# A change to a kernel

A Trainium2 kernel in raw Bass. Each change is traced through the code before it is run; then its result is given, and at the end why.

## The inputs

From the reference program:

~~~python
D_MODEL = 1024
BATCH = 1
SEQ = 512
DEPTH = 1
GMLP_WIDTH = 512
GMLP_GROUPS = 4
GMLP_GROUP_DIM = GMLP_WIDTH // GMLP_GROUPS
CHUNK = 128
ATTN_PATTERNS = ((128, 1), (512, 4), (2048, 16))
N_ATTN_GROUPS = len(ATTN_PATTERNS)
HEADS_PER_GROUP = 4
HEAD_DIM = 128
ATTN_GROUP_WIDTH = HEADS_PER_GROUP * HEAD_DIM
ATTN_WIDTH = N_ATTN_GROUPS * ATTN_GROUP_WIDTH
ROPE_DIM = HEAD_DIM // 4
ROPE_THETA = 500000.0
N_BRANCHES = 2
D_FF = 4 * D_MODEL
D_IN = 2 * GMLP_WIDTH + 3 * ATTN_WIDTH + N_BRANCHES * D_MODEL
NORM_EPS = 1e-6
MASK_VALUE = -1e30
DEPTH_2 = 2
CHUNK_2 = 64
N_MIXERS = 4
N_A = len(range(0, DEPTH_2, N_MIXERS))
N_B = len(range(1, DEPTH_2, N_MIXERS))
N_C = len(range(2, DEPTH_2, N_MIXERS))
N_D = len(range(3, DEPTH_2, N_MIXERS))
EPS = 1e-6
Q_BLOCK = 128
MLA_HEADS = 16
MLA_NOPE = 64
MLA_ROPE = 32
MLA_QK = MLA_NOPE + MLA_ROPE
MLA_V = 64
MLA_Q_RANK = 384
MLA_KV_RANK = 256
ROPE_BASE = 10000.0
ML_HEADS = 4
ML_QK = D_MODEL // 8
ML_V = D_MODEL // 4
def setup_inputs(seed=0):
    out = dict(first_inputs(seed))
    for name, value in second_inputs(seed + 1).items():
        if name != "x":
            out[name + "_2"] = value
    return out
def setup_inputs(seed=0):
    import zlib
    import numpy as np
    out = dict(_drawn_inputs(seed))
    spreads = {}
    factors = {'b_gate': 8.0,
     'ln_v_bias': 4.227,
     'norm_mix_2': 4.472,
     'norm_ffn_2': 3.105,
     'mla_q_norm_2': 8.0,
     'mla_kv_norm_2': 8.0,
     'mla_q_gain_2': 8.0,
     'mla_k_gain_2': 8.0,
     'mlstm_head_norm_2': 8.0}
    for name, (base, spread) in spreads.items():
        noise = np.random.default_rng([zlib.crc32(name.encode()), seed]).standard_normal(out[name].shape)
        drawn = base * np.exp(spread * noise) if base else spread * noise
        out[name] = __import__('jax').numpy.asarray(drawn.astype(out[name].dtype))
    for name, factor in factors.items():
        out[name] = (out[name] * factor).astype(out[name].dtype)
    return out
~~~

## The kernel

This version passes the check below. Parts that the changes do not touch are left out, as marked.

~~~python
from contextlib import ExitStack
import concourse.bass as bass
from concourse import mybir
P = 128
S = 512
D = 1024
NT = S // P
KD = D // P
UC = 2048
GW = 512
NG = 3
NH = 4
# ... lines 13 to 18 left out
LH, LQK, LV = 4, 128, 256
CAP = 15.0
EPS = 1e-6
NEG = -1e30
# ... lines 23 to 31 left out
MUL, ADD, SUB, MAXOP, MINOP, BYP = ALU.mult, ALU.add, ALU.subtract, ALU.max, ALU.min, ALU.bypass
class Count:
    def __init__(self, handle):
        self.sem, self.base = handle, 0
    def at(self, n):
        return self.base + n
    def passed(self, n):
        self.base += n
    def copy(self):
        c = Count(self.sem)
        c.base = self.base
        return c
# ... lines 44 to 49 left out
PRODUCTS = {"P1": ("A11", "W", True, 0, 0), "P5": ("S1", "V", True, 1, 1), "P6": ("S2", "W", False, 0, 1),
# ... lines 51 to 59 left out
def plan_units(A):
# ... lines 61 to 63 left out
    def add(groups, *views, side=False, held=0):
        off, pieces, total = 0, [], sum(v.shape[1] * v.shape[2] for v in views)
# ... lines 66 to 71 left out
    at = {}
# ... lines 73 to 97 left out
        at[name] = len(units)
# ... lines 99 to 102 left out
        at[name], chunks[name] = len(units), []
# ... lines 104 to 158 left out
    for _ in range(2):
        add(0, kpn(A["w_in"][0])[:, 0:1, 0:128])
    return units, at, chunks
def build(nc, A, out, stop_after=99):
    with ExitStack() as ctx:
        def sb(name, shape, dt=F32):
            return ctx.enter_context(nc.sbuf_tensor(name, shape, dt))
        def count(name):
            return Count(ctx.enter_context(nc.semaphore(name)))
        units, at, chunks = plan_units(A)
# ... lines 169 to 204 left out
        SCR = sb("scratch", [P, 16384])
        KEYROWS = sb("key_rows", [P, 1024])
        IDENT = sb("ident", [P, P])
        CM = sb("chunk_masks", [P, 2, S])
        MASK = sb("masks", [P, MW], BF16)
        COLS = sb("gain_columns", [P, 10, KD])
        SM = sb("small", [P, 512])
# ... lines 212 to 218 stand in the diff
        MROPES = SM[:, 232:360]
        MGAINS = SM[:, 168:232].rearrange("p (j e) -> p j e", j=2)
        (C_PRE, C_MLP, C_N0, C_F0, C_N1, C_F1, C_HEAD, C_GATE) = range(8)
# ... lines 222 to 235 left out
        ms = count("mean_squares")
        rt = count("roots")
        rs = count("rstd_ready")
        xn = count("normed_tiles")
        tp = count("transposed")
        th = count("T_hi_made")
        tl = count("T_lo_made")
        ev = count("psum_evacuated")
        v1 = count("vector_step")
        resid = count("residual_updated")
        fr = count("relu_made")
        fs = count("square_made")
# ... lines 248 to 252 left out
        sc = count("scores_done")
        smk = count("scores_masked")
        smx = count("score_max_ready")
        pex = count("probs_ready")
        ptr = count("probs_transposed")
        pte = count("probs_T_in_sbuf")
        pvd = count("values_done")
        ond = count("heads_normed")
        rcp = count("denominators_inverted")
        otd = count("heads_transposed")
# ... lines 263 to 286 left out
        drained = count("heads_gated")
        cleared = count("constants_set")
        n_sv = count("norm_squares_beside")
        row_st = count("rows_written_out")
# ... lines 291 to 300 left out
        pre_ld = count("first_gain_rows_landed")
        x1_ld = count("second_tile_landed")
        first_ld = count("first_rows_landed")
# ... lines 304 to 309 stand in the diff
            for off, k, n, view, step in units[u].pieces:
                z = raw(units[u].slot)
                if step == n:
                    slot = z[:, off:off + k * n].rearrange("p (k n) -> p k n", k=k)
                else:
                    slot = z[:, 0:k * step].rearrange("p (k n) -> p k n", k=k)[:, :, off:off + n]
# ... lines 316 to 320 left out
        def split_hi(act, u):
# ... lines 322 to 328 left out
            act.activation(WH[:, u % 2, 0:c], raw(units[u].slot)[:, 0:c], ACT.Copy).then_inc(w_hi, 1)
# ... lines 330 to 336 left out
            def _(sp):
                for u in range(u0, u1):
                    load_unit(sp, u + 2)
        def group_T(pe, u, off, step, kt, bank, srch, srcl, k0=0, width=S, ready=None):
# ... lines 341 to 347 left out
        def group_N(pe, u, off, step, n, kt, out_ap, t, srch, srcl, k0=0, ready=None):
# ... lines 349 to 364 left out
        def norm_halves(which, banks_a, banks_b, part, whole=False, apart=False, behind=False):
            XN = SCR[:, 0:NT * D].rearrange("p (t d) -> p t d", t=NT)
            s0, s1, m0, root, rstd = (SM[:, 432 + i * NT:436 + i * NT] for i in range(5))
# ... lines 368 to 374 left out
            class Steps:
# ... lines 376 to 379 left out
                def last_sum(act, t):
# ... lines 381 to 386 left out
                    act.activation(root[:, t:t + 1], s1[:, t:t + 1], ACT.Sqrt, scale=1.0 / D,
                                   bias=EPSC if whole else m0[:, t:t + 1]).then_inc(rtc.sem, 1)
# ... lines 389 to 464 left out
                def hi_banks(act, h, bs):
                    half = slice(2 * h * P, 2 * h * P + 2 * P)
                    for b in bs:
                        bank = (banks_a, banks_b)[h][b]
# ... lines 469 to 474 left out
                def lo_banks(dve, h, bs):
                    half = slice(2 * h * P, 2 * h * P + 2 * P)
                    for b in bs:
                        bank = (banks_a, banks_b)[h][b]
# ... lines 479 to 506 left out
        def gmlp(block):
            u0 = at["gmlp"]
            ROWS = SCR[:, 16128:16128 + P]
# ... lines 510 to 521 left out
            ve, root, rstd = (SM[:, 80 + 4 * i:84 + 4 * i] for i in range(3))
# ... lines 523 to 558 left out
            def _(pool):
                for t in range(NT):
                    pool.wait_ge(ev.sem, ev.at(t + 1))
                    for c in range(NT):
                        pool.dma_start(VG[t::NT, c, :], VR[32 * c:32 * c + 32, t, :]).then_inc(v_ld.sem, 16)
# ... lines 564 to 726 left out
        def dilated(block, gated, drawn):
            u0 = at["att"]
            gb = groups_total[u0 - 1]
            QK = SCR[:, 0:6144].rearrange("p (b g j s) -> p b g j s", b=2, g=NG, j=2)
            VN = SCR[:, 6144:9216].rearrange("p (b t e) -> p b t e", b=2, t=NT)
            QKW = SCR[:, 0:6144]
            SB = SCR[:, 9216:9728]
            PT = SCR[:, 9728:10240]
# ... lines 735 to 740 left out
            low, den, rden = (SM[:, 36 + 4 * n:40 + 4 * n] for n in range(3))
# ... lines 742 to 744 left out
            NFILL = 10
# ... lines 746 to 765 left out
            tail = []
            @block.sync
            def _(sp):
                sp.dma_start(COS, A["c_cos1"]).then_inc(stage_ld.sem, 16)
                sp.dma_start(SIN, A["c_sin1"]).then_inc(stage_ld.sem, 16)
                for u in range(u0, u0 + 5 * NH + 2):
                    load_unit(sp, u + 2)
            @block.gpsimd
            def _(pool):
                def values_in_row(h):
                    pool.wait_ge(ev.sem, ev.at(NFILL * (h + 1)))
                    if h:
                        pool.wait_ge(pvd.sem, pvd.at(NT * h))
                    for s in range(NT + 1):
                        i0, i1 = max(32 * s - 16, 0), min(32 * s + 16, P)
                        o = 64 if s == 0 else 0
                        pool.dma_start(VS[o:o + NT * (i1 - i0), s, :], VN[i0:i1, h % 2, :, 0:P]).then_inc((nat_v if s < 2 else nat_w).sem, 16)
                pool.wait_ge(gated.sem, gated.at(4))
                pool.memset(VS[0:64, 0, :], 0.0)
                pool.memset(VS[64:P, NT, :], 0.0).then_inc(cleared.sem, 1)
                pool.wait_ge(cleared.sem, cleared.at(1))
                values_in_row(0)
                for h in range(NH):
                    for t in range(NT):
                        pool.wait_ge(ond.sem, ond.at(NT * h + t + 1))
                        pool.dma_start(OS[32 * t:32 * t + 32, 2, :, sent(h)], OS[:, 0, t, sent(h)]).then_inc(nat_o.sem, 16)
                    if h + 1 < NH:
                        values_in_row(h + 1)
# ... lines 794 to 828 left out
                def turn(h, t):
                    i = NT * h + t
                    pe.wait_ge(pex.sem, pex.at(i + 1))
                    if i:
                        pe.wait_ge(pte.sem, pte.at(i))
                    for n2 in range(4):
                        mm = pe.transpose(PS[:, 3, n2 * P:n2 * P + P], SB[:, n2 * P:n2 * P + P], IDENT[:, :])
                    mm.then_inc(ptr.sem, 1)
                def values(h, t):
                    i = NT * h + t
                    if t == 0:
                        pe.wait_ge(ev.sem, ev.at(NFILL * (h + 1)))
                    pe.wait_ge(pte.sem, pte.at(i + 1))
                    if i:
                        pe.wait_ge(ond.sem, ond.at(i))
                    for g in (1, 2):
                        pe.matmul(PS[:, 5, P:2 * P], PT[:, (g + 1) * P:(g + 2) * P], VN[:, h % 2, t, g * P:g * P + P],
                                  start=g == 1, stop=g == 2)
                    if t == 0:
                        pe.wait_ge(nat_v.sem, nat_v.at(16 * 2 * (h + 1)))
                    if t == 1:
                        pe.wait_ge(nat_w.sem, nat_w.at(16 * 3 * (h + 1)))
                    for c in range(2):
                        mm = pe.matmul(PS[:, 5, 0:P], PT[:, c * P:c * P + P], VS[:, t + c, :], start=c == 0, stop=c == 1)
                    mm.then_inc(pvd.sem, 1)
# ... lines 854 to 1038 left out
            def _(sp):
                for u in range(u0 + 2, u0 + 12):
                    load_unit(sp, u + 2)
            @block.tensor
            def _(pe):
                n = 4
                for j in range(2):
                    for q in range(0 if j else 2, 4):
                        u = u0 + 6 * j + q
                        pe.wait_ge(w_lo, u + 1)
                        for c in range(2):
                            if n >= 8:
                                pe.wait_ge(ev.sem, ev.at(n - 8 + 1 if n - 8 < 8 else 8))
                            if n in (16, 20):
                                pe.wait_ge(v1.sem, v1.at(4 if n == 16 else 8))
                            if n == 5:
                                pe.wait_ge(ond.sem, ond.at(0))
                            if n == 6:
                                last_head()
                            if n == 7:
                                pe.wait_ge(attended.sem, attended.at(NH))
                            group_T(pe, u, c * P, 256, KD, n % 8, NTH, NTL)
                            n += 1
                    for b in range(2):
                        u = u0 + 6 * j + 4 + b
                        pe.wait_ge(w_lo, u + 1)
                        if j == 0:
                            pe.wait_ge((gated, attended)[b].sem, (gated.at(4), attended.at(NH))[b])
                        for c in range(4):
                            pe.wait_ge(ev.sem, ev.at(8 * j + 4 * b + c + 1))
                            group_T(pe, u, c * P, 512, 4, n % 8, AH, AL, k0=4 * b)
                            n += 1
            @block.scalar
            def _(act):
                act.wait_ge(ev.sem, ev.at(0))
                for j in range(2):
                    for q in range(4):
                        early = j == 0 and q < 2
                        if j or q == 3:
                            split_hi(act, u0 + 6 * j + q + 1)
                        for c in range(2):
                            n = 16 * j + 2 * q + c
                            act.wait_ge(gemm, gb + n + 1)
                            b, d = q // 2, 2 * (q % 2) + c
                            if j and b:
                                act.wait_ge(v1.sem, v1.at(12))
                            act.activation(SG[:, 2 if b else j, d, :], SG[:, 0, d, :] if early else PS[:, n % 8, :], ACT.Sigmoid,
                                           bias=col(C_GATE + b, 4 * j + d)).then_inc(ev.sem, 1)
                    split_hi(act, u0 + 6 * j + 5)
                    split_hi(act, u0 + 6 * j + 6)
                act.wait_ge(gemm, gb + 24)
                for k in range(KD):
                    act.wait_ge(v1.sem, v1.at(8 + k + 1 if k < 4 else 16 + 2 * (k - 4) + 2))
                    act.activation(NTH[:, k, :], SG[:, k // 4, k % 4, :], ACT.Copy).then_inc(th.sem, 1)
                    if k == KD - 2:
                        split_hi(act, u0 + 13)
# ... lines 1095 to 1140 left out
        def out_product(block, name, gain, banks, nxt, srch, srcl, ready, early, freed, ahead=0):
# ... lines 1142 to 1153 left out
            def _(sp):
                if gain is not None:
                    sp.dma_start(G, gain.to_broadcast([P, D])).then_inc(stage_ld.sem, 16)
                for u in range(u0, u0 + 4):
                    load_unit(sp, u + 2)
# ... lines 1159 to 1382 left out
                def _(pool):
                    pool.wait_ge(stage_ld.sem, stage_in.at(16))
                    for t in (2, 3):
                        pool.wait_ge(acc.sem, acc.at(ended + added[0][t]))
                        pool.tensor_tensor(by_end(TMP, 0, t), acc_half(side(0, t), t), G[:, 512 * side(0, t):512 * side(0, t) + 512], MUL).then_inc(qp.sem, 1)
# ... lines 1388 to 1732 left out
        def mla_down(block, norm, came, banks, banks2):
# ... lines 1734 to 1740 left out
            s0, s1, m0, root, rstd = (SM[:, 472 + 8 * i:480 + 8 * i] for i in range(5))
# ... lines 1742 to 1744 left out
            def _(sp):
                for u in range(u0, u0 + 3):
                    load_unit(sp, u + 2)
            @block.gpsimd
            def _(pool):
                pool.wait_ge(kr_c.sem, kr_c.at(NT))
                pool.wait_ge(tp.sem, tp.at(3))
                for t in range(NT):
                    for c in range(NT):
                        pool.dma_start(KR[t::NT, c, :], KRR[32 * c:32 * c + 32, t, :]).then_inc(kr_ld.sem, 16)
# ... lines 1755 to 1848 left out
        def mla(block, CKV, banks):
            u0 = at["mla"]
            gb = groups_total[u0 - 1]
            NTRI = NT * (NT + 1) // 2
            PT = SCR[:, 0:NTRI * P]
# ... lines 1854 to 1859 left out
            QK = SCR[:, 2688:8832].rearrange("p (b j t h e) -> p b j t h e", b=2, j=2, t=NT, h=4)
            SQ = SCR[:, 8832:10368]
            MV1 = MV + 1
            VN = SCR[:, 10368:10368 + 32 * MV1].rearrange("p (b t h e) -> p b t h e", b=2, t=NT, h=4)
# ... lines 1864 to 1868 left out
            ssum, mean, root, rstd = (SM[:, i * 32:i * 32 + 32] for i in range(4))
            mx = SM[:, 128:132]
            rden = SM[:, 136:144].rearrange("p (b t) -> p b t", b=2)
# ... lines 1872 to 1875 left out
            off = {3: 0, 2: 512, 0: 896, 1: 1024}
            S_AT = {3: (0, 0), 2: (1, 0), 0: (1, 3 * P), 1: (2, 0)}
# ... lines 1878 to 1882 left out
            tail = []
# ... lines 1884 to 1898 left out
            idx = {job: m for m, job in enumerate(order)}
            emptied, turned = [], []
# ... lines 1901 to 1906 left out
            def bank(m):
# ... lines 1908 to 1910 left out
            def _(sp):
                for u in range(u0, u0 + 8):
                    load_unit(sp, u + 2)
            @block.tensor
            def _(pe, ev=ev.copy(), tl=tl.copy(), pex=pex.copy(), a1=a1.copy(), pte=pte.copy(), ond=ond.copy(), fs=fs.copy(), ropes=ropes.copy()):
# ... lines 1916 to 1962 left out
                def turn(n, c):
                    pe.wait_ge(pex.sem, pex.at(4 * n + RAISED[c]))
                    if c == 2:
                        pe.wait_ge(pte.sem, pte.at(2 * n + 1))
                    elif n:
                        pe.wait_ge((pte, a1)[c].sem, (pte.at(2 * n), a1.at(n))[c])
                    for i, (t, j) in enumerate(CHUNKS[c]):
                        mm = pe.transpose(PS[:, 4 if c == 1 else 3, i * P:i * P + P], SB[:, off[t] + j * P:off[t] + j * P + P], IDENT[:, :])
                    mm.then_inc(ptr.sem, 1)
                def values(n):
                    if n:
                        pe.wait_ge(ond.sem, ond.at(n))
                    for t in ORDER:
                        if t == 2:
                            pe.wait_ge(a1.sem, a1.at(n + 1))
                        elif t != 0:
                            pe.wait_ge(pte.sem, pte.at(2 * n + (1 if t == 3 else 2)))
                        for j in range(t + 1):
                            mm = pe.matmul(PS[:, 6, t * MV1:t * MV1 + MV1], PT[:, off[t] + j * P:off[t] + j * P + P],
                                           VN[:, n // 4 % 2, j, n % 4, :], start=j == 0, stop=j == t)
                    mm.then_inc(pvd.sem, 1)
# ... lines 1984 to 2010 left out
            def _(act):
# ... lines 2012 to 2042 left out
                def exps(n):
                    for i, t in enumerate(ORDER):
# ... lines 2045 to 2047 left out
                        act.activation(SB[:, off[t]:off[t] + w], SB[:, off[t]:off[t] + w], ACT.Exp,
                                       bias=nms[:, n % 2, t:t + 1], scale=qs[:, n // 4 % 2, t, n % 4:n % 4 + 1]).then_inc(pex.sem, 1)
# ... lines 2050 to 2106 left out
            def _(pool):
                for g in range(2, 4):
                    pool.wait_ge(xn.sem, xn.at(g + 1))
                    pool.wait_ge(ms.sem, ms.at(3 * g + 1))
                    pool.wait_ge(ev.sem, ev.at(emptied[idx[("kv", g, NT - 1)]]))
                    k = QKB[:, g % 2, 1536:3072]
                    pool.tensor_tensor(SQ, k, k, MUL).then_inc(sq.sem, 1)
            @block.vector
            def _(dve):
# ... lines 2116 to 2159 left out
                def normed(n):
# ... lines 2161 to 2164 left out
                    dve.tensor_tensor(ON[:, :, n % 2 * MV:n % 2 * MV + MV], out[:, :, 0:MV],
                                      rden[:, n % 2, :].unsqueeze(2).to_broadcast([P, NT, MV]), MUL).then_inc(ond.sem, 1)
                def out_lo(pair):
                    m = idx[("out", pair)]
                    dve.wait_ge(ev.sem, ev.at(emptied[m]))
                    dve.tensor_tensor(by_residue(NTL[:, pair, :]), in_order(PS[:, bank(m), :]),
                                      by_residue(NTH[:, pair, :].bitcast(F32)), SUB).then_inc(tl.sem, 1)
                dve.memset(ONES, 1.0).then_inc(cleared.sem, 1)
                split_lo(dve, u0 + 1)
                for k in range(2):
                    dve.wait_ge(th.sem, ckv_hi.at(k + 1))
                    dve.scalar_tensor_tensor(in_place(AL[:, 3 + k, :]), by_tile(PS[:, banks[k], :]), col(C_MISC, 3 + k),
                                             in_place(AH[:, 3 + k, :].bitcast(F32)), MUL, SUB).then_inc(tl.sem, 1)
# ... lines 2178 to 2201 left out
                for n in range(MH):
# ... lines 2203 to 2206 left out
                    dve.wait_ge(ptr.sem, ptr.at(3 * n + 2))
                    if n:
                        dve.wait_ge(pvd.sem, pvd.at(n))
                    dve.tensor_copy(PT[:, 4 * P:8 * P], PS[:, 4, :]).then_inc(a1.sem, 1)
# ... lines 2211 to 2238 left out
            qsc.passed(4); cleared.passed(1)
# ... lines 2240 to 2242 left out
                elif j == 0:
                    pe.wait_ge(made.sem, made.at(MH // 2 - 1))
            return tail, lambda pe, k: pe.wait_ge(made.sem, made.at(k + 1)), freed, (bank(len(order) - 2), bank(len(order) - 1))
# ... lines 2246 to 2267 stand in the diff
            ROWS = (KEYROWS[:, 0:S], KEYROWS[:, S:2 * S], CM[:, 0, :], SCR[:, 15360:15360 + S])
            order = [("f", 0, f) for f in range(4)] + [("v", 0, 0), ("v", 0, 1)] + [("f", 0, f) for f in (4, 5)]
            for h in range(LH):
                more = h + 1 < LH
# ... lines 2272 to 2278 left out
            idx = {job: m for m, job in enumerate(order)}
            bank_of = [2 + job[2] if job[0] == "v" else banks[m] if m < 4 else m % 2 for m, job in enumerate(order[:-2])] + [6, 7]
            emptied = [sum(1 for job in order[:m + 1] if job[0] != "out") for m in range(len(order))]
# ... lines 2282 to 2285 left out
            def _(sp):
                sp.dma_start(WR, A["mlstm_w_if_2"][0].rearrange("(k p) n -> p k n", p=P)).then_inc(stage_ld.sem, 16)
                for c in range(2):
                    sp.dma_start(BI[c], A["mlstm_b_if_2"][0:1, LH * c:LH * c + LH].rearrange("o n -> n o")).then_inc(stage_ld.sem, 16)
                for u in range(u0, u0 + 12):
                    load_unit(sp, u + 2)
# ... lines 2292 to 2303 stand in the diff
                        n = same[-1]
                        if order[n][0] == "out":
                            pe.wait_ge(drained.sem, drained.at(order[n][1] + 1))
                        else:
                            pe.wait_ge(ev.sem, ev.at(emptied[n]))
# ... lines 2309 to 2318 left out
                def job(what):
                    m = idx[what]
                    bank = bank_of[m]
                    freed(m)
                    if what[0] == "f":
# ... lines 2324 to 2326 left out
                        if f // 2 == 1:
                            group_T(pe, u, (f % 2) * KD * P, P, KD, bank, NTH, NTL)
                        else:
                            group_T(pe, u, (f % 2) * P, 256, KD, bank, NTH, NTL)
# ... lines 2331 to 2337 stand in the diff
                                mm = pe.transpose(PS[:, bank, (t % 2) * LV + c * P:(t % 2) * LV + c * P + P],
                                                  VT[:, c, t * P:t * P + P], IDENT[:, :])
                        mm.then_inc(tp.sem, 1)
                    else:
                        k = what[1]
                        pe.wait_ge(xn.sem, xn.at(NT * (k // 2 + 1)))
                        for t in range(NT):
                            mm = pe.transpose(PS[:, bank, t * P:t * P + P], HS[:, k // 2 % 2, t, (k % 2) * P:(k % 2) * P + P], IDENT[:, :])
                        mm.then_inc(otd.sem, 1)
# ... lines 2347 to 2375 stand in the diff
                first_half(1, 0)
                norm.turned(pe, 1)
                pe.wait_ge(w_lo, u0 + 2)
# ... lines 2379 to 2386 left out
                    first_half(f, 1)
                job(("v", 0, 0))
                job(("v", 0, 1))
# ... lines 2390 to 2396 stand in the diff
                pe.wait_ge(v1.sem, v1.at(10))
                for h in range(LH - 1):
# ... lines 2399 to 2405 stand in the diff
                    if h == 0:
                        job(("f", 1, 2))
                    job(("v", h + 1, 0))
# ... lines 2409 to 2412 left out
                    values(h)
                    job(("f", h + 1, 4))
                    job(("f", h + 1, 5))
# ... lines 2416 to 2422 stand in the diff
            def _(act):
                def empty(what):
                    m = idx[what]
                    bank = PS[:, bank_of[m], :]
                    if what[0] == "f":
# ... lines 2428 to 2431 left out
                        if f < 2:
                            act.activation(in_place(VT[:, f, :]), by_tile(bank), ACT.Copy).then_inc(ev.sem, 1)
                        elif f < 4:
                            act.activation(in_place(QK[:, h % 2, f - 2, :]), by_tile(bank), ACT.Copy,
                                           scale=(1.0, float(LQK) ** -0.5)[f - 2]).then_inc(ev.sem, 1)
                        else:
                            act.activation(OGT[:, 2 * h + f - 4, :], bank, ACT.Sigmoid).then_inc(ev.sem, 1)
# ... lines 2439 to 2445 stand in the diff
                split_hi(act, u0 + 1)
                for t in (2, 3):
# ... lines 2448 to 2461 left out
                act.activation(LF, LF, ACT.Exp, scale=-CAP).then_inc(a1.sem, 1)
                act.wait_ge(a1.sem, a1.at(4))
                act.activation(LF, LF, ACT.Ln, bias=1.0).then_inc(a1.sem, 1)
# ... lines 2465 to 2469 left out
                act.wait_ge(gate.sem, gate.at(2))
                act.activation(EM, PS[:, 6, 0:32].rearrange("p (t n) -> p t n", t=NT)[:, :, 4:8], ACT.Exp).then_inc(a1.sem, 1)
# ... lines 2472 to 2494 stand in the diff
                    if more:
                        if h == 0:
# ... lines 2497 to 2504 left out
                    act.wait_ge(ond.sem, ond.at(h + 1))
                    for t in range(NT):
                        if h or t:
                            act.wait_ge(sq.sem, sq.at(4 * h + t))
                        act.activation(JUNK, HS[:, h % 2, t, :], ACT.Square,
                                       accum_out=ssum[:, t:t + 1]).then_inc(sq.sem, 1)
                    act.wait_ge(ms.sem, ms.at(h + 1))
                    act.activation(root, mean, ACT.Sqrt).then_inc(rt.sem, 1)
# ... lines 2513 to 2517 left out
            def _(dve):
                def lo(h, f):
                    split_lo(dve, u0 + 3 * h + f // 2 + 1)
                def drain(k):
                    dve.wait_ge(otd.sem, otd.at(k + 1))
                    dve.scalar_tensor_tensor(by_residue(OT[:, k % 2, :]), in_order(PS[:, bank_of[idx[("out", k)]], :]), col(C_HEAD, k),
                                             by_residue(OGT[:, k, :]), MUL, MUL).then_inc(drained.sem, 1)
                def out_lo(k):
                    dve.wait_ge(th.sem, th.at(k + 1))
                    dve.tensor_tensor(AL[:, k, :], OT[:, k % 2, :], AH[:, k, :].bitcast(F32), SUB).then_inc(tl.sem, 1)
# ... lines 2528 to 2535 left out
                dve.memset(ONE, 1.0).then_inc(c_cast.sem, 1)
                dve.wait_ge(gate.sem, gate.at(1))
                for c, row in enumerate((GI, LF)):
                    dve.tensor_scalar(in_place(row), by_tile(PS[32 * c:32 * c + LH, banks[4], :]), BI[c], None, ADD).then_inc(v1.sem, 1)
                dve.wait_ge(a1.sem, a1.at(2))
                dve.tensor_scalar(GI, GI, CAP, None, MUL).then_inc(v1.sem, 1)
# ... lines 2542 to 2544 left out
                dve.tensor_tensor_scan(NB, ONE, LF, 0.0, MUL, ADD).then_inc(v1.sem, 1)
                dve.wait_ge(v1.sem, v1.at(5))
                dve.tensor_tensor(RA, GI, NB, ADD).then_inc(v1.sem, 1)
                dve.wait_ge(v1.sem, v1.at(6))
                dve.tensor_tensor_scan(RNM, RA, RA, 0.0, MAXOP, MAXOP).then_inc(v1.sem, 1)
                dve.wait_ge(v1.sem, v1.at(7))
                dve.tensor_scalar(RNA, RNM, -1.0, None, MUL).then_inc(v1.sem, 1)
                dve.wait_ge(v1.sem, v1.at(8))
# ... lines 2553 to 2593 stand in the diff
                    if more:
                        lo(h + 1, 2)
                    for i in range(2):
                        if h and more:
# ... lines 2598 to 2606 stand in the diff
                    dve.wait_ge(sq.sem, sq.at(4 * h + 4))
                    dve.tensor_scalar(mean, ssum, 1.0 / LV, EPS, MUL, ADD).then_inc(ms.sem, 1)
                    dve.wait_ge(rt.sem, rt.at(h + 1))
                    dve.reciprocal(rstd, root).then_inc(fr.sem, 1)
                    dve.wait_ge(fr.sem, fr.at(h + 1))
                    for t in range(NT):
                        dve.tensor_scalar(HS[:, h % 2, t, :], HS[:, h % 2, t, :], rstd[:, t:t + 1], None, MUL).then_inc(xn.sem, 1)
                for i in range(2):
                    drain(2 * LH - 2 + i)
                for i in range(2):
                    out_lo(2 * LH - 2 + i)
# ... lines 2618 to 2628 stand in the diff
            return tail, lambda pe, k: pe.wait_ge(made.sem, made.at(k + 1)), freed
        with nc.Block() as block:
            def all_ks(j):
# ... lines 2632 to 2636 left out
            up, dn, turn = bank_sets(banks)
            norm = norm_halves(C_MLP, *turn[0], halves, whole=True)
            early = [(0, range(NT), 0, 4), (1, range(NT), 4, KD)]
# ... lines 2640 to 2645 left out
            up, dn, turn = bank_sets(banks)
            norm = norm_halves(C_F0, *turn[0], halves)
            old = KD - 1
            early = [(0, (0, 1), 0, 4), tail[0:1], (0, (2, 3), 0, 4), tail[1:2], (1, (0, 1), 4, old), tail[2:3], (1, (2, 3), 4, old),
                     (1, range(NT), old, KD)]
            came = out_product(block, "out2", None, banks, norm, NTH, NTL, made, early, freed, ahead=1)
            after = norm_halves(C_N1, *turn[1], by_end)
            came = ffn(block, "ffn2", None, up, dn, norm, came, after, False)
            tail, made, freed = mlstm(block, after, came, (dn[0], dn[1], up[0], up[1], 4))
            banks = ((0, 1, 2, 3), (4, 5, 6, 7))
# ... lines 2656 to 2663 stand in the diff
    import numpy as np
    c = {"c_ident": np.eye(P, dtype=np.float32)}
    i = np.arange(P)[:, None]
    j = np.arange(P)[None, :]
    key = np.arange(2 * P)[None, :] - 64
    apart = key - i
    inside = np.abs(apart) <= RADIUS
    ok = [inside, inside & (key >= 0), inside & (key < P)]
    ok.append(np.abs(j - i) * NT <= RADIUS * DIL[1])
    ok.append((NT * (j - i) % DIL[2] == 0) & (np.abs(j - i) * NT <= RADIUS * DIL[2]))
    c["c_masks"] = np.where(np.concatenate(ok, 1), 0.0, NEG).astype(np.float32)
# ... lines 2675 to 2681 stand in the diff
        e = (e * 2 / np.float32(rotary)) if rotary else e / np.float32(half)
        inv = np.power(np.float64(theta), -e.astype(np.float64)).astype(np.float32)
        return (np.arange(S, dtype=np.float32)[:, None] * inv[None, :]).astype(np.float64)
    a = angles(16, 500000.0, 32)
    a = a.reshape(P, NT, 16).transpose(1, 0, 2).reshape(S, 16)
    cs, sn = np.cos(a).astype(np.float32), np.sin(a).astype(np.float32)
# ... lines 2688 to 2700 left out
def kernel(**inputs):
# ... lines 2702 to 2709 left out
    for name, a in given.items():
        arrays[f"in_{name}_dram"] = a
        views[name] = nc.dram_tensor(f"in_{name}_dram", a.shape, _mybir.dt.from_np(a.dtype), kind="ExternalInput").ap()
    outs = []
    for i, (shape, dtype) in enumerate(_OUTS):
        dt = _mybir.dt.from_np(_np.dtype(dtype))
        outs.append(nc.dram_tensor(f"out_{i}_dram", shape, dt, kind="ExternalOutput").ap())
# ... lines 2717 to 2720 left out
~~~

## The check

Each version is built for the chip and then run in the instruction-level simulator with its race detector on. The run must end, and the outputs must be finite and agree with the reference within bounds. A version can fail by a data race, a semaphore race, a deadlock, NaN or inf, wrong values, a read of memory that it has not written, or a refusal by the build. The simulator fills memory that was never written with NaN and refuses most reads of bytes that still belong to an earlier tile. The race detector takes semaphore waits and drains, with what follows from them, as order. Queue order serves between TensorE's matmuls and transposes, except in the row-tile case below; on another engine it does not order a compute instruction's write after an earlier compute instruction's read, whatever the distance. It also counts as data races, when nothing orders them, two engines on one PSUM bank and 32-partition quadrant, reads included; two matmuls from different row tiles of one tiling mode into one bank and quadrant; and two Pool instructions in which different Q7 cores both read or both write the same 16 partitions, the cores being counted from each operand's start partition. A wait on an engine's compute instruction covers its earlier compute instructions. Most reads of SBUF or PSUM bytes last written under another tensor's name are refused, padding included.

## Change 1, to the kernel above

~~~diff
--- before.py
+++ after.py
@@ -212,7 +212,7 @@
         WFH = sb("gate_weights_hi", [P, KD, 36], F32R)
         WFL = sb("gate_weights_lo", [P, KD, 36], F32R)
         EM = SM[:, 400:416].rearrange("p (t h) -> p t h", t=NT)
-        NACOL = SM[:, 416:432].rearrange("p (t h) -> p t h", t=NT)
+        ACOL = SM[:, 416:432].rearrange("p (t h) -> p t h", t=NT)
         PS = ctx.enter_context(nc.psum_tensor("psum", [P, 8, 512], F32))
         EPSC = SM[:, 162:163]
         GC = SM[0:MQK, 160:162]
@@ -304,6 +304,7 @@
         first_hi = count("first_rows_hi")
         first_lo = count("first_rows_lo")
         hsum = count("hidden_sums")
+        ones = count("value_ones_set")
         def raw(slot):
             return RAW[:, slot, :] if slot < 2 else SCR[:, 8192 + UC * (slot - 2):8192 + UC * (slot - 1)]
         def land(sp, u):
@@ -2246,22 +2247,24 @@
         def mlstm(block, norm, came, banks):
             u0 = at["mlstm"]
             gb = groups_total[u0 - 1]
-            NTRI = NT * (NT + 1) // 2
             HS = SCR[:, 0:2048].rearrange("p (b t e) -> p b t e", b=2, t=NT)
             VT = SCR[:, 2048:3072].rearrange("p (c s) -> p c s", c=2)
             OT = SCR[:, 3072:4096].rearrange("p (b s) -> p b s", b=2)
             OGT = SCR[:, 4096:8192].rearrange("p (k s) -> p k s", k=KD)
             QK = SCR[:, 8192:10240].rearrange("p (b j s) -> p b j s", b=2, j=2)
-            VN = SCR[:, 10240:12288].rearrange("p (b t e) -> p b t e", b=2, t=NT)
-            ZB = SCR[:, 12288:13568]
-            PT = SCR[:, 13568:14848]
-            JUNK = SCR[:, 14848:15104]
-            WR = SCR[:, 15104:15168].rearrange("p (k n) -> p k n", k=KD)
-            BI = (SCR[0:LH, 15168:15169], SCR[32:32 + LH, 15168:15169])
-            GI, LF, NB, RA, RNA, RNM, ONE = (SCR[0:LH, 11264 + 512 * i:11776 + 512 * i] for i in range(7))
-            den, dab, dmx, rden, ssum, mean, root, rstd = (SM[:, 200 + 4 * i:204 + 4 * i] for i in range(8))
-            off = [t * (t + 1) // 2 * P for t in range(NT)]
-            S_AT = {3: (2, 0), 2: (3, 0), 0: (3, 3 * P), 1: (4, 0)}
+            VN = SCR[:, 10240:10240 + 8 * (LV + 1)].rearrange("p (b t e) -> p b t e", b=2, t=NT)
+            ZB = SCR[:, 12296:14856].rearrange("p (b w) -> p b w", b=2)
+            JUNK = SCR[:, 14856:15112]
+            WR = SCR[:, 15112:15176].rearrange("p (k n) -> p k n", k=KD)
+            BI = (SCR[0:LH, 15176:15177], SCR[32:32 + LH, 15176:15177])
+            GI, LF, NB, RA, RNA, RNM, ONE = (SCR[0:LH, 11272 + 512 * i:11784 + 512 * i] for i in range(7))
+            DEN = PS[:, 4:8, LV:LV + 1].rearrange("p t e -> p (t e)")
+            dab, dmx, rden, ssum, mean, root, rstd = (SM[:, 200 + 4 * i:204 + 4 * i] for i in range(7))
+            S_AT = {0: (2, 0, 0), 1: (3, 0, 4 * P), 3: (3, 3 * P, 7 * P), 2: (4, 0, 8 * P)}
+            def place(h, j):
+                b, c, o = S_AT[j]
+                w = S - j * P
+                return PS[:, b, c:c + w], ZB[:, h % 2, o:o + w], w
             res_in, added_in = came
             tail = []
             ROWS_OUT = nc.dram_tensor("gate_rows_dram", [LH, S], F32, kind="Internal").ap()
@@ -2292,12 +2295,15 @@
             @block.gpsimd
             def _(pool):
                 pool.wait_ge(v1.sem, v1.at(6))
-                pool.dma_start(ROWS_OUT, RA).then_inc(row_st.sem, 16)
+                pool.memset(VN[:, 0, :, LV:LV + 1], 1.0).then_inc(ones.sem, 1)
+                pool.memset(VN[:, 1, :, LV:LV + 1], 1.0).then_inc(ones.sem, 1)
+                pool.wait_ge(v1.sem, v1.at(8))
+                pool.dma_start(ROWS_OUT, RNA).then_inc(row_st.sem, 16)
                 pool.wait_ge(row_st.sem, row_st.at(16))
                 for h in range(LH):
                     pool.dma_start(ROWS[h], ROWS_OUT[h:h + 1, :].to_broadcast([P, S])).then_inc(row_ld.sem, 16)
             @block.tensor
-            def _(pe, ev=ev.copy(), drained=drained.copy(), xn=xn.copy(), smk=smk.copy(), pte=pte.copy(), rs=rs.copy(), ond=ond.copy()):
+            def _(pe, ev=ev.copy(), drained=drained.copy(), xn=xn.copy(), smk=smk.copy(), ond=ond.copy()):
                 def freed(m):
                     same = [n for n in range(m) if bank_of[n] == bank_of[m]]
                     if same:
@@ -2331,7 +2337,7 @@
                     elif what[0] == "v":
                         h, i = what[1:]
                         if h:
-                            pe.wait_ge((pte, rs)[i].sem, (pte.at(2 * h - 1), rs.at(h))[i])
+                            pe.wait_ge(smk.sem, smk.at(4 * h - 3 + 2 * i))
                         pe.wait_ge(ev.sem, ev.at(emptied[idx[("f", h, 1)]]))
                         for t in (2 * i, 2 * i + 1):
                             for c in range(2):
@@ -2347,29 +2353,22 @@
                 def scores(h):
                     pe.wait_ge(ev.sem, ev.at(emptied[idx[("f", h, 3)]]))
                     if h:
-                        pe.wait_ge(pte.sem, pte.at(2 * h))
-                        pe.wait_ge(rs.sem, rs.at(h))
-                    for t in S_AT:
-                        b, c = S_AT[t]
-                        w = (t + 1) * P
-                        pe.matmul(PS[:, b, c:c + w], QK[:, h % 2, 0, t * P:t * P + P], QK[:, h % 2, 1, 0:w],
+                        pe.wait_ge(smk.sem, smk.at(4 * h))
+                    for j in S_AT:
+                        if h and j == 2:
+                            pe.wait_ge(ond.sem, ond.at(h))
+                        pe.matmul(place(h, j)[0], QK[:, h % 2, 1, j * P:j * P + P], QK[:, h % 2, 0, j * P:S],
                                   start=True, stop=True).then_inc(sc.sem, 1)
-                def turn(h):
+                def values(h):
                     pe.wait_ge(smk.sem, smk.at(4 * h + 4))
-                    for i in range(NTRI):
-                        mm = pe.transpose(PS[:, 2 + i // 4, (i % 4) * P:(i % 4) * P + P], ZB[:, i * P:i * P + P], IDENT[:, :])
-                        if i % 4 == 3 or i == NTRI - 1:
-                            mm.then_inc(ptr.sem, 1)
-                def values(h):
-                    pe.wait_ge(pte.sem, pte.at(2 * h + 2))
-                    pe.wait_ge(rs.sem, rs.at(h + 1))
+                    pe.wait_ge(ones.sem, ones.at(2))
+                    pe.wait_ge(ev.sem, ev.at(emptied[idx[("v", h, 1)]]))
                     if h:
                         pe.wait_ge(ond.sem, ond.at(h))
                     for t in range(NT):
                         for j in range(t + 1):
-                            mm = pe.matmul(PS[:, 6 + t // 2, (t % 2) * LV:(t % 2) * LV + LV],
-                                           PT[:, off[t] + j * P:off[t] + j * P + P], VN[:, h % 2, j, :],
-                                           start=j == 0, stop=j == t)
+                            mm = pe.matmul(PS[:, 4 + t, 0:LV + 1], place(h, j)[1][:, (t - j) * P:(t - j) * P + P],
+                                           VN[:, h % 2, j, :], start=j == 0, stop=j == t)
                     mm.then_inc(pvd.sem, 1)
                 pe.wait_ge(w_lo, u0 + 1)
                 first_half(0, 0)
@@ -2390,7 +2389,7 @@
                 job(("f", 0, 4))
                 pe.wait_ge(v1.sem, v1.at(9))
                 for t in range(NT):
-                    for c, r in ((0, RNA), (4, RNM)):
+                    for c, r in ((0, RA), (4, RNM)):
                         mm = pe.transpose(PS[:, 6, 8 * t + c:8 * t + c + 4], r[:, t * P:t * P + P], IDENT[0:LH, 0:LH])
                 mm.then_inc(gate.sem, 1)
                 job(("f", 0, 5))
@@ -2399,7 +2398,6 @@
                     scores(h)
                     job(("f", h + 1, 0))
                     job(("f", h + 1, 1))
-                    turn(h)
                     for i in range(2):
                         if h:
                             job(("out", 2 * h - 2 + i))
@@ -2416,7 +2414,7 @@
                 job(("out", 2 * LH - 4))
                 scores(LH - 1)
                 job(("out", 2 * LH - 3))
-                tail.extend((lambda: turn(LH - 1), lambda: values(LH - 1)))
+                tail.append(lambda: values(LH - 1))
                 for i in range(2):
                     tail.append(lambda i=i: job(("out", 2 * LH - 2 + i)))
             @block.scalar
@@ -2439,7 +2437,7 @@
                     else:
                         h, i = what[1:]
                         act.wait_ge(tp.sem, tp.at(turned[m]))
-                        act.activation(VN[:, h % 2, 2 * i:2 * i + 2, :], bank.rearrange("p (t e) -> p t e", t=2), ACT.Copy).then_inc(ev.sem, 1)
+                        act.activation(VN[:, h % 2, 2 * i:2 * i + 2, 0:LV], bank.rearrange("p (t e) -> p t e", t=2), ACT.Copy).then_inc(ev.sem, 1)
                 def out_hi(k):
                     act.wait_ge(drained.sem, drained.at(k + 1))
                     act.activation(AH[:, k, :], OT[:, k % 2, :], ACT.Copy).then_inc(th.sem, 1)
@@ -2472,23 +2470,18 @@
                 empty(("f", 0, 5))
                 for h in range(LH):
                     more = h + 1 < LH
-                    for i, t in enumerate(S_AT):
-                        w = (t + 1) * P
+                    for i, j in enumerate(S_AT):
+                        z = place(h, j)[1]
                         act.wait_ge(smx.sem, smx.at(4 * h + i + 1))
-                        act.activation(ZB[:, off[t]:off[t] + w], ZB[:, off[t]:off[t] + w], ACT.Exp,
-                                       bias=NACOL[:, t, h:h + 1]).then_inc(pex.sem, 1)
+                        act.activation(z, z, ACT.Exp, bias=ACOL[:, j, h:h + 1]).then_inc(pex.sem, 1)
                     for f in (0, 1):
                         if more:
                             empty(("f", h + 1, f))
                     if not more:
                         for i in range(2):
                             out_hi(2 * h - 2 + i)
-                    for c in (0, 2):
-                        act.wait_ge(ptr.sem, ptr.at(3 * h + c + 1))
-                        if h and c == 0:
-                            act.wait_ge(pvd.sem, pvd.at(h))
-                        w = min(4 * c + 4, NTRI)
-                        act.activation(PT[:, 4 * c * P:w * P], PS[:, 2 + c, 0:(w - 4 * c) * P], ACT.Copy).then_inc(pte.sem, 1)
+                    if h:
+                        act.wait_ge(pvd.sem, pvd.at(h))
                     for i in range(2):
                         if h and more:
                             out_hi(2 * h - 2 + i)
@@ -2553,41 +2546,27 @@
                 dve.tensor_tensor(RNM, NB, RNA, ADD).then_inc(v1.sem, 1)
                 lo(0, 4)
                 dve.wait_ge(a1.sem, a1.at(6))
-                dve.tensor_copy(NACOL, PS[:, 6, 0:32].rearrange("p (t n) -> p t n", t=NT)[:, :, 0:4]).then_inc(v1.sem, 1)
+                dve.tensor_copy(ACOL, PS[:, 6, 0:32].rearrange("p (t n) -> p t n", t=NT)[:, :, 0:4]).then_inc(v1.sem, 1)
                 for h in range(LH):
                     more = h + 1 < LH
                     if not more:
                         drain(2 * h - 2)
                     dve.wait_ge(row_ld.sem, row_ld.at(16 * LH))
-                    if h:
-                        dve.wait_ge(ptr.sem, ptr.at(3 * h))
-                    for t in S_AT:
-                        w = (t + 1) * P
-                        dve.tensor_tensor(ZB[:, off[t]:off[t] + w], ROWS[h][:, 0:w], CM[:, 1, S - w:S], ADD).then_inc(smx.sem, 1)
+                    for j in S_AT:
+                        _, z, w = place(h, j)
+                        dve.tensor_tensor(z, ROWS[h][:, j * P:S], CM[:, 1, 0:w], ADD).then_inc(smx.sem, 1)
                     if more:
                         lo(h + 1, 0)
                     else:
                         drain(2 * h - 1)
-                    for i, t in enumerate(S_AT):
-                        b, c = S_AT[t]
-                        w = (t + 1) * P
-                        dve.wait_ge(sc.sem, sc.at(4 * h + (1, 3, 4)[b - 2]))
+                    for i, j in enumerate(S_AT):
+                        s, z, w = place(h, j)
+                        dve.wait_ge(sc.sem, sc.at(4 * h + i + 1))
                         dve.wait_ge(pex.sem, pex.at(4 * h + i + 1))
-                        z = ZB[:, off[t]:off[t] + w]
-                        dve.tensor_tensor_reduce(z, PS[:, b, c:c + w], z, 1.0, 0.0, MUL, ADD, den[:, t:t + 1]).then_inc(smk.sem, 1)
-                    dve.wait_ge(smk.sem, smk.at(4 * h + 4))
-                    dve.scalar_tensor_tensor(dab, den, -1.0, den, MUL, MAXOP).then_inc(fs.sem, 1)
-                    dve.wait_ge(fs.sem, fs.at(2 * h + 1))
-                    dve.tensor_tensor(dmx, dab, EM[:, :, h], MAXOP).then_inc(fs.sem, 1)
-                    dve.wait_ge(fs.sem, fs.at(2 * h + 2))
-                    dve.reciprocal(rden, dmx).then_inc(rcp.sem, 1)
+                        dve.tensor_tensor(z, s, z, MUL).then_inc(smk.sem, 1)
                     for i in range(2):
                         if not more:
                             out_lo(2 * h - 2 + i)
-                    dve.wait_ge(ptr.sem, ptr.at(3 * h + 2))
-                    if h:
-                        dve.wait_ge(pvd.sem, pvd.at(h))
-                    dve.tensor_copy(PT[:, 4 * P:8 * P], PS[:, 3, :]).then_inc(rs.sem, 1)
                     for i in range(2):
                         if h and more:
                             drain(2 * h - 2 + i)
@@ -2598,9 +2577,14 @@
                             out_lo(2 * h - 2 + i)
                     if not more:
                         split_lo(dve, u0 + 13)
+                    dve.wait_ge(pvd.sem, pvd.at(h + 1))
+                    dve.scalar_tensor_tensor(dab, DEN, -1.0, DEN, MUL, MAXOP).then_inc(fs.sem, 1)
+                    dve.wait_ge(fs.sem, fs.at(2 * h + 1))
+                    dve.tensor_tensor(dmx, dab, EM[:, :, h], MAXOP).then_inc(fs.sem, 1)
+                    dve.wait_ge(fs.sem, fs.at(2 * h + 2))
+                    dve.reciprocal(rden, dmx).then_inc(rcp.sem, 1)
                     dve.wait_ge(rcp.sem, rcp.at(h + 1))
-                    dve.wait_ge(pvd.sem, pvd.at(h + 1))
-                    dve.tensor_tensor(HS[:, h % 2, :, :], PS[:, 6:8, :].rearrange("p b (t e) -> p (b t) e", t=2),
+                    dve.tensor_tensor(HS[:, h % 2, :, :], PS[:, 4:8, 0:LV],
                                       rden.unsqueeze(2).to_broadcast([P, NT, LV]), MUL).then_inc(ond.sem, 1)
                     if more:
                         lo(h + 1, 4)
@@ -2618,11 +2602,11 @@
             made, drawn = tl.copy(), drained.copy()
             for s in (smk, sc, pex, smx, sq, xn):
                 s.passed(4 * LH)
-            for s in (ond, pvd, rcp, ms, rt, rs, fr):
+            for s in (ond, pvd, rcp, ms, rt, fr):
                 s.passed(LH)
             stage_ld.passed(48); row_st.passed(16); row_ld.passed(16 * LH); a1.passed(6); v1.passed(10); c_cast.passed(1); tp.passed(2 * LH); ev.passed(emptied[-1])
             gate.passed(2); drained.passed(2 * LH); th.passed(2 * LH)
-            otd.passed(2 * LH); tl.passed(2 * LH); ptr.passed(3 * LH); pte.passed(2 * LH); fs.passed(2 * LH)
+            otd.passed(2 * LH); tl.passed(2 * LH); fs.passed(2 * LH); ones.passed(2)
             def freed(pe, j, t):
                 if (j, t) in ((0, 0), (0, 1), (2, 2), (2, 3)):
                     pe.wait_ge(drawn.sem, drawn.at(2 * LH + t - 3))
@@ -2656,8 +2640,8 @@
             up, dn, turn = bank_sets(banks)
             norm = norm_halves(C_F1, *turn[0], halves)
             old = KD - 2
-            early = [(0, (0,), 0, 4), (0, (1,), 0, 2), tail[0:1], (0, (1,), 2, 4), tail[1:2], (0, (2,), 0, 4), (1, (0, 1, 2), 4, old),
-                     tail[2:3], tail[3:4], (0, (3,), 0, 4), (1, (3,), 4, old), (1, range(NT), old, KD)]
+            early = [(0, (0,), 0, 4), tail[0:1], (0, (1,), 0, 4), (0, (2,), 0, 4), (1, (0, 1, 2), 4, old),
+                     tail[1:2], tail[2:3], (0, (3,), 0, 4), (1, (3,), 4, old), (1, range(NT), old, KD)]
             came = out_product(block, "out3", None, banks, norm, AH, AL, made, early, freed, ahead=1)
             ffn(block, "ffn3", None, up, dn, norm, came, None, False, last=True)
 def constants():
@@ -2675,7 +2659,7 @@
     j = np.arange(S)[None, :] - (S - P)
     cm = np.zeros((P, 2, S), np.float32)
     cm[:, 0, :] = np.where((j >= 64) & (i < 64), NEG, 0.0)
-    cm[:, 1, :] = np.where(j > i, NEG, 0.0)
+    cm[:, 1, :] = np.where(i > j + S - P, NEG, 0.0)
     c["c_cm"] = cm
     def angles(half, theta, rotary):
         e = np.arange(half, dtype=np.float32)
~~~

### Trace

1. Hunks, in order.
- SM[416:432] is renamed from NACOL to ACOL, and a new Count `ones` is made.
- Layout: VN rows grow to 257 wide (SCR 10240:12296). ZB is doubled (12296:14856), PT is dropped, and JUNK, WR, BI and the gate rows shift by 8. DEN is column 256 of banks 4..7. S_AT is keyed by key block.
- Pool: two memsets of ones, then the DMA sends RNA after v1 8.
- PE: the copied counts lose `pte` and `rs`. The v jobs wait on `smk`, scores are transposed, `turn` is removed, and `values` uses banks 4..7.
- Gate transposes send RA; tail has 3 entries, not 4.
- ACT: VN is written at 0:LV, exps use `place`, and the PT copies are removed.
- DVE: ROWS[j*P:S] plus CM, a plain product, and the denominator taken from DEN after `pvd`.
- Bookkeeping adds `ones.passed(2)`, the `early` list is reordered, and the `c_cm` plane 1 is flipped.

2. Layout. VN has 8*257 = 2056 columns, ending at 12296. ZB has 2*1280, ending at 14856. JUNK ends at 15112, WR at 15176, BI at 15177, all below ROWS[3] at 15360. The seven gate rows start at 11272 and end at 14856. In ZB the pieces are 0:512 (j=0), 512:896 (j=1), 896:1024 (j=3) and 1024:1280 (j=2). No two pieces overlap.

3. Do the ones overwrite live rows? The VN[1] ones fall at 11524, 11781, 12038 and 12295, inside GI and LF on partitions 0..3. LF's last reader is the NB scan (v1 5) and GI's is the RA add (v1 6). `pool.wait_ge(v1.sem, v1.at(6))` covers both.

4. Does ZB overwrite rows still in use? ZB[0] covers NB, RA and part of RNA. RNA leaves by DMA before `row_ld` 64. RA and RNM are read by PE before gate 2; ACT waits `gate.at(2)`, then makes EM (a1 6), and DVE waits `a1.at(6)`. ZB[0] is written after both waits, so this is closed. For h>=2, ZB[h%2] was read by values(h-2), and DVE waited `pvd.at(h)` at the end of iteration h-1.

5. Arithmetic. Weight(t, j) is exp(RNA_t + RA_j). The broadcast row is now RNA over queries and the bias ACOL is RA over keys. With lhsT = QK[1] block j and rhs = QK[0] from j*P, the result is keys by queries. The mask column index c gives `i > c`, so key after query gets NEG. In values(h), block (t-j)*P of `place(h, j)` is keys by queries t, as lhsT should be. The mathematics holds. Other readers of CM plane 1 could only be in lines left out.

6. Banks 2 and 3. The job v,1,0 waits `smk.at(1)`, which is the bank 2 read. The job v,1,1 waits `smk.at(3)`, which is j=1 and j=3, both in bank 3. These match the S_AT order 0, 1, 3, 2.

7. Banks 4..7. Scores j=2 go to bank 4 after `ond.at(h)`. values(h) overwrites bank 4 after `smk.at(4*h+4)`. Bank 6 held the gate transposes, and PE waits `v1.at(10)`, the ACOL copy, which itself follows EM. In the out3 list, banks 4 and 5 would next be used after job out 6, which waits `xn` 16, later than the DVE read of values(3). No open access appears here.

8. ACT's removed block held two `ptr` waits and one `pvd` wait. The `ptr` waits guarded only the PT copies. The `pvd.at(h)` wait guards VN[(h+1)%2] against values(h-1), and it is kept.

9. New operands. `dve.scalar_tensor_tensor(dab, DEN, -1.0, DEN, MUL, MAXOP)` has both tensor inputs in PSUM. The Trainium skill's PSUM page says a VectorE instruction may take at most one tensor input from PSUM, and that given two, trn2 reads the second as zeros and reports no error. On the chip `dab` would be max(-den, 0), which is wrong for positive den. Whether the builder refuses it is not shown in the printed lines. This is a fault, but how it surfaces is open. The HS multiply has one PSUM input and is legal.

10. The new count `ones`. Pool increments it twice in total. In `values`, PE does `pe.wait_ge(ones.sem, ones.at(2))`. With base 0 the value is 2 for h = 0, 1, 2, which are traced inside the tensor function, and those are met.

11. When is values(3) traced? `tail.append(lambda: values(LH - 1))` stores it, and the tail goes back through `return tail, ...`. The `early` list of out3 carries `tail[0:1]` into `out_product`, after mlstm has returned. Is `ones` frozen by then? The PE signature copies `ev`, `drained`, `xn`, `smk` and `ond`, but not `ones`. `passed` mutates the object with `self.base += n`, and mlstm runs `ones.passed(2)` before returning. At the late call base is 2, so `ones.at(2)` is 4.

12. Could the body be traced late for every h instead? Uncopied counts such as `v1.at(9)` and `v1.at(10)` stand in the same body, with `v1.passed(10)` later. Deferred tracing would ask for 19 and 20 there. The body is therefore traced at once, and only the tail lambdas are late. The other counts whose thresholds `values` reads (`smk`, `ev`, `ond`) are copies. `pvd` is only incremented through its handle.

13. Run of the end. PE does tile 0 of out3 with k 0..3, then values(3). It waits `smk` 16, which is met, and then `ones` >= 4, while the semaphore stays at 2. The printed increments are only the two memsets. PE stops. DVE stops at `pvd.at(4)`, ACT at `ond.at(4)`, and the tail's out jobs and all of out3 never issue.

14. The reordered list is otherwise harmless. `freed(0,0)` needs drained 5 and `freed(0,1)` needs drained 6, and both drains precede values(3) in DVE order.

15. Ranking. The unmet wait for `ones` is certain on every schedule. The double PSUM input would come first only if the build checks for it, or show as wrong values if a run could end. The run cannot end, so the forecast is a hang at values(3), with a build refusal as the main alternative.

Verdict before the run: it deadlocks (chance of passing: 3 in 100).

### Result

The version was refused by the build.

~~~text
AssertionError: scalar_tensor_tensor: in0 and in1 cannot both be in PSUM; an instruction reads at most one non-scalar input from PSUM (copy one to SBUF first)
  line 2701, in kernel: build(nc, views, outs[0], STOP)
  line 2638, in build: tail, made, freed = mlstm(block, after, came, (dn[0], dn[1], up[0], up[1], 4))
  line 2510, in mlstm: @block.vector
  line 2581, in _: dve.scalar_tensor_tensor(dab, DEN, -1.0, DEN, MUL, MAXOP).then_inc(fs.sem, 1)
~~~

## Trying a fix

Step 9 found this: the assertion at line 2581 names in0 and in1 of `scalar_tensor_tensor`, both `DEN` in PSUM. A repair must read `DEN` once per instruction. The patch also mends step 11's uncopied `ones` and an early `sc` wait on bank 3.

~~~diff
--- before.py
+++ after.py
@@ -2304,5 +2304,5 @@
                     pool.dma_start(ROWS[h], ROWS_OUT[h:h + 1, :].to_broadcast([P, S])).then_inc(row_ld.sem, 16)
             @block.tensor
-            def _(pe, ev=ev.copy(), drained=drained.copy(), xn=xn.copy(), smk=smk.copy(), ond=ond.copy()):
+            def _(pe, ev=ev.copy(), drained=drained.copy(), xn=xn.copy(), smk=smk.copy(), ond=ond.copy(), ones=ones.copy()):
                 def freed(m):
                     same = [n for n in range(m) if bank_of[n] == bank_of[m]]
@@ -2562,5 +2562,5 @@
                     for i, j in enumerate(S_AT):
                         s, z, w = place(h, j)
-                        dve.wait_ge(sc.sem, sc.at(4 * h + i + 1))
+                        dve.wait_ge(sc.sem, sc.at(4 * h + (1, 3, 4)[S_AT[j][0] - 2]))
                         dve.wait_ge(pex.sem, pex.at(4 * h + i + 1))
                         dve.tensor_tensor(z, s, z, MUL).then_inc(smk.sem, 1)
@@ -2579,7 +2579,7 @@
                         split_lo(dve, u0 + 13)
                     dve.wait_ge(pvd.sem, pvd.at(h + 1))
-                    dve.scalar_tensor_tensor(dab, DEN, -1.0, DEN, MUL, MAXOP).then_inc(fs.sem, 1)
+                    dve.tensor_tensor(dab, DEN, EM[:, :, h], MAXOP).then_inc(fs.sem, 1)
                     dve.wait_ge(fs.sem, fs.at(2 * h + 1))
-                    dve.tensor_tensor(dmx, dab, EM[:, :, h], MAXOP).then_inc(fs.sem, 1)
+                    dve.scalar_tensor_tensor(dmx, DEN, -1.0, dab, MUL, MAXOP).then_inc(fs.sem, 1)
                     dve.wait_ge(fs.sem, fs.at(2 * h + 2))
                     dve.reciprocal(rden, dmx).then_inc(rcp.sem, 1)
~~~

`max(-DEN, max(DEN, EM))` equals the old denominator, with one PSUM input each and two `fs` increments per head. The copied `ones` keeps values(3) at threshold 2. DVE now reads bank 3 only after `sc` reaches 4h+3, so the j=3 matmul cannot share the bank with the j=1 read; that matmul precedes the `ond` wait, so no cycle forms. Left-out readers of CM plane 1 or of the moved scratch remain the main risk. Chance of passing: 83 in 100.

The patched version passed the check.

The run confirms that the patched version builds and passes; it was not run on a chip. The three mended places were tried together, so the copied `ones` and the `sc` thresholds are not proven one by one. The patch cures the fault and keeps the transposed scores. It gives up one overlap: the product of block 1 no longer runs beside the matmul of block 3. The printed lines show no other place to mend.

## Why change 1 failed

The rule that decides is that a VectorE instruction takes at most one tensor input from PSUM. The build enforces it, and the Trainium skill's PSUM page gives the same limit. Before the change the same form read `den`, a slice of `SM` in SBUF filled by `tensor_tensor_reduce`, so no PSUM operand was involved. The refusal falls while the `@block.vector` body is being built, so no program results.

The trace in hindsight. Step 9 quoted the refused line and the rule, but left it open whether the build enforces it. Step 15 then ranked the `ones` wait first. Even on the trace's own findings, a build check comes before any run. The `@block.vector` body is also built inside `mlstm`, before `out_product` takes up the tail lambdas.

The hang of steps 11 to 13 follows from the printed code, but the failing version was never run, so no run showed it. The patched version removes it with `ones=ones.copy()`. Step 13's closing claim that all of out3 never issues goes too far: by its own account, tile 0 of out3 with k 0..3 is issued before values(3).

Step 6 covered the PE waits on bank 3 but missed a third fault there. In order 0, 1, 3, 2, blocks 1 and 3 share bank 3. `sc.at(4 * h + i + 1)` lets DVE read block 1 at 4h+2, while the matmul for block 3, the one giving 4h+3, may still be writing. The removed line used `(1, 3, 4)[b - 2]`, and the patched version restores those thresholds. No run showed that bank conflict either.

To carry over. When a change moves a value from SBUF to PSUM, recheck every VectorE instruction that reads it twice or beside another PSUM tensor, and rank a build refusal ahead of any fault that needs a run. When two score blocks share a PSUM bank and its quadrants, check that every read by another engine is ordered against every matmul into them, either by the reader waiting for the matmul or by the matmul waiting for the read.
